# A change to a kernel

A Trainium2 kernel in Tile for eight cores. Each change is traced through the code before it is run; then its result is given, and at the end why.

## The inputs

From the reference program:

~~~python
D_MODEL = 1024
BATCH = 1
SEQ = 512
DEPTH = 1
CHUNK = 64
N_MEM = 256
EPS = 1e-6
NEG_INF = -1e30
N_NORMS = 6
BRANCH_DIM = D_MODEL // 2
N_BRANCH = 3
HEAD_DIM = 64
A_Q_HEADS = BRANCH_DIM // HEAD_DIM
A_KV_HEADS = 2
A_GROUP = A_Q_HEADS // A_KV_HEADS
A_Q_DIM = A_Q_HEADS * HEAD_DIM
A_KV_DIM = A_KV_HEADS * HEAD_DIM
WINDOW = 128
WINDOW_CHUNKS = WINDOW // CHUNK
ATT_BLOCK = 128
SGU_CHUNK = 128
SGU_GROUPS = 4
SGU_DIM = BRANCH_DIM
SGU_GROUP_DIM = SGU_DIM // SGU_GROUPS
POOL_WINDOWS = (2, 4, 8, 16)
POOL_GROUPS = 4
POOL_DIM = BRANCH_DIM
POOL_GROUP_DIM = POOL_DIM // POOL_GROUPS
IN_SIZES = (A_Q_DIM, A_KV_DIM, A_KV_DIM, SGU_DIM, SGU_DIM, POOL_DIM, N_BRANCH * D_MODEL)
IN_DIM = A_Q_DIM + 2 * A_KV_DIM + 2 * SGU_DIM + POOL_DIM + N_BRANCH * D_MODEL
MEM_HEADS = 4
MEM_HEAD_DIM = 128
MEM_DIM = MEM_HEADS * MEM_HEAD_DIM
D_FF = 4 * D_MODEL
kernel_name = "hybrid_gated_parallel_streaming_trunk"
_drawn_inputs = setup_float32
def setup_float32(seed: int = 0) -> dict:
    key = jax.random.key(0)
    ks = jax.random.split(key, 20)
    f32 = jnp.float32
    def dense(k, shape, fan_in):
        return jax.random.normal(k, shape, f32) * (fan_in ** -0.5)
    return {
        "x": jax.random.normal(ks[0], (BATCH, SEQ, D_MODEL), f32),
        "mem": jax.random.normal(ks[1], (BATCH, N_MEM, D_MODEL), f32),
        "g_norm": 1.0 + 0.1 * jax.random.normal(ks[2], (DEPTH, N_NORMS, D_MODEL), f32),
        "g_mem": 1.0 + 0.1 * jax.random.normal(ks[3], (DEPTH, D_MODEL), f32),
        "w_in": dense(ks[4], (DEPTH, D_MODEL, IN_DIM), D_MODEL),
        "attn_sinks": 0.5 * jax.random.normal(ks[5], (DEPTH, A_Q_HEADS), f32),
        "w_spatial": dense(ks[6], (DEPTH, SGU_GROUPS, SGU_CHUNK, SGU_CHUNK), SGU_CHUNK),
        "b_spatial": 1.0 + 0.1 * jax.random.normal(ks[7], (DEPTH, SGU_GROUPS, SGU_CHUNK), f32),
        "g_sgu": 1.0 + 0.1 * jax.random.normal(ks[8], (DEPTH, SGU_DIM), f32),
        "w_pool": dense(ks[9], (DEPTH, POOL_GROUPS, POOL_GROUP_DIM, POOL_GROUP_DIM), POOL_GROUP_DIM),
        "pool_scale": 1.0 + 0.1 * jax.random.normal(ks[10], (DEPTH, POOL_DIM), f32),
        "w_branch": dense(ks[11], (DEPTH, N_BRANCH, BRANCH_DIM, D_MODEL), BRANCH_DIM),
        "w_out": dense(ks[12], (DEPTH, D_MODEL, D_MODEL), D_MODEL),
        "w_q_mem": dense(ks[13], (DEPTH, D_MODEL, MEM_DIM), D_MODEL),
        "w_kv_mem": dense(ks[14], (DEPTH, D_MODEL, 2 * MEM_DIM), D_MODEL),
        "w_o_mem": dense(ks[15], (DEPTH, MEM_DIM, D_MODEL), MEM_DIM),
        "w_up": dense(ks[16], (DEPTH, D_MODEL, D_FF), D_MODEL),
        "w_down": dense(ks[17], (DEPTH, D_FF, D_MODEL), D_FF),
    }
def setup_float32(seed=0):
    import zlib
    import numpy as np
    out = dict(_drawn_inputs(seed))
    spreads = {}
    factors = {'attn_sinks': 23.983}
    for name, (base, spread) in spreads.items():
        noise = np.random.default_rng([zlib.crc32(name.encode()), seed]).standard_normal(out[name].shape)
        drawn = base * np.exp(spread * noise) if base else spread * noise
        out[name] = __import__('jax').numpy.asarray(drawn.astype(out[name].dtype))
    for name, factor in factors.items():
        out[name] = (out[name] * factor).astype(out[name].dtype)
    return out
def setup_inputs():
    return {k: jnp.asarray(v).astype(jnp.bfloat16) for k, v in setup_float32(0).items()}
~~~

## The kernel

This version passes the check below.

~~~python
import concourse.bass as bass
from concourse import mybir
A8 = ("core_a", "core_b", "hbm")
A4 = ("core_a", "core_b")
BF = mybir.dt.bfloat16
F32 = mybir.dt.float32
ACT = mybir.ActivationFunctionType
OP = mybir.AluOpType
AX = mybir.AxisListType
ENG = mybir.EngineType
G = [list(range(8))]
EPS = 1e-6
NEG = -1e30
def input_shard_spec():
    return {
        "attn_sinks": (None, A8),
        "w_spatial": (None, A4, None, None),
        "b_spatial": (None, A4, None),
        "g_sgu": (None, A8),
        "w_branch": (None, None, None, A8),
        "w_out": (None, A8, None),
        "w_kv_mem": (None, None, A8),
        "w_up": (None, None, A8),
        "w_down": (None, A8, None),
    }
def kernel(tc, ins, outs):
    nc = tc.nc
    with tc.sbuf_pool(name="sb", bufs=1) as sb, tc.sbuf_pool(name="wk", bufs=2) as wk, \
            tc.psum_pool(name="ps", bufs=5) as ps, tc.psum_pool(name="pt", bufs=2) as pt, \
            tc.psum_pool(name="pw", bufs=1) as pwp:
        xch = dict(
            sstA=sb.tile([128, 8, 4], F32, name="sstA", tag="sstA"),
            ycA=sb.tile([128, 8, 256], BF, name="ycA", tag="ycA"),
            ybA=sb.tile([128, 8, 256], BF, name="ybA", tag="ybA"),
            yaA=sb.tile([128, 8, 256], BF, name="yaA", tag="yaA"),
            kvA=sb.tile([128, 8, 256], BF, name="kvA", tag="kvA"),
            hfA=sb.tile([128, 8, 512], BF, name="hfA", tag="hfA"),
            eA0=sb.tile([128, 8, 256], BF, name="eA0", tag="eA0"),
            eA1=sb.tile([128, 8, 256], BF, name="eA1", tag="eA1"),
            dA0=sb.tile([128, 8, 256], BF, name="dA0", tag="dA0"),
            dA1=sb.tile([128, 8, 256], BF, name="dA1", tag="dA1"),
            oA=sb.tile([128, 8, 512], BF, name="oA", tag="oA"),
        )
        names = list(xch)
        with tc.collective(replica_groups=G, shared_outs=[t[:] for t in xch.values()], sems=len(names)) as cc:
            def exch(nm, src, **kw):
                dst, sem = xch[nm][:], cc.sems[names.index(nm)]
                inc = cc.remote_dma_broadcast_einops(dst, src, remote_sem=sem, **kw)
                cc.wait_inc(sem, inc, acquire=[dst])
            with tc.manual_schedule(engines={ENG.PE, ENG.Activation, ENG.DVE, ENG.Pool, ENG.SP}):
                body(tc, nc, ins, ins["x"][0], outs[0], sb, wk, ps, pt, pwp, xch, exch)
AG = "R p f -> S p R f"
def body(tc, nc, ins, x, out, sb, wk, ps, pt, pwp, xch, exch):
    te, ve, se, ge, sp = nc.tensor, nc.vector, nc.scalar, nc.gpsimd, nc.sync
    def T(shape, dt, name, tag=None):
        return sb.tile(shape, dt, name=name, tag=tag or name)
    def W(shape, dt, name, tag, bufs=None):
        return wk.tile(shape, dt, name=name, tag=tag, **({"bufs": bufs} if bufs else {}))
    def P(name, dt=F32, cols=512):
        return ps.tile([128, cols], dt, name=name, tag="mm")
    def PT(name, dt=BF, cols=1024):
        return pt.tile([128, cols], dt, name=name, tag="tr")
    def after(dma, inst):
        tc.add_manual_dep(dma.ins, inst.ins.name,
                          mybir.DependencyInfo(mybir.DependencyClass.Sync, mybir.DependencyReason.DATA), reason="pace")
        return dma
    xt = T([128, 4, 1024], BF, "xt", "b1")
    for i in range(4):
        sp.dma_start(out=xt[:, i, :], in_=x[i * 128:(i + 1) * 128, :])
    gv_in = T([128, 128], BF, "gv_in")
    se.dma_start(out=gv_in[0:48, :], in_=ins["g_norm"][0].rearrange("j (k p) -> (j k) p", p=128))
    se.dma_start(out=gv_in[48:52, :], in_=ins["pool_scale"][0].rearrange("(g p) -> g p", p=128))
    gmem = T([128, 8], BF, "gmem")
    pid = sp.partition_id()
    kvh = pid // 4
    win_v = ins["w_in"][0].rearrange("(k p) c -> p k c", p=128)
    wsv = T([128, 8, 64], BF, "wsv")
    wqk = T([128, 8, 128], BF, "wqk")
    wvc = T([128, 8, 128], BF, "wvc")
    wsu = T([128, 8, 64], BF, "wsu")
    wg = T([128, 8, 384], BF, "wg", "b3")
    def load_in(dst, col, n=64):
        return sp.dma_start(out=dst, in_=win_v[:, :, bass.ds(col, n)])
    load_in(wsv[:], pid * 64 + 1280)
    load_in(wqk[:, :, 0:64], pid * 64)
    load_in(wqk[:, :, 64:128], kvh * 64 + 512)
    load_in(wsu[:], pid * 64 + 768)
    load_in(wvc[:, :, 0:64], kvh * 64 + 640)
    load_in(wvc[:, :, 64:128], pid * 64 + 1792)
    for n in (2, 1):
        load_in(wg[:, :, n * 128:(n + 1) * 128], pid * 128 + (2304 + 1024 * n), 128)
    wpl = T([128, 4, 128], BF, "wpl")
    sp.dma_start(out=wpl[:], in_=ins["w_pool"][0].rearrange("g c d -> c g d"))
    wb = ins["w_branch"][0]
    wb2 = T([128, 4, 128], BF, "wb2")
    sp.dma_start(out=wb2[:], in_=wb[2].rearrange("(g c) d -> c g d", c=128))
    se.preload_act_table_set("exp_and_others")
    ident_f = T([128, 128], F32, "ident_f")
    ge.memset(ident_f[:], 0.0)
    ge.affine_select(out=ident_f[:], in_=ident_f[:], compare_op=OP.not_equal, fill=1.0, base=0,
                     pattern=[[-1, 128]], channel_multiplier=1)
    dts = T([128, 128], F32, "dts")
    ge.iota(dts[:], pattern=[[1, 128]], base=0, channel_multiplier=-1, allow_small_or_imprecise_dtypes=True)
    tp1 = T([128, 128], F32, "tp1")
    ge.iota(tp1[:], pattern=[[1, 128]], base=1, channel_multiplier=0, allow_small_or_imprecise_dtypes=True)
    sink = T([128, 1], BF, "sink")
    ge.dma_start(out=sink[:], in_=ins["attn_sinks"][0].partition_broadcast(128))
    mask = T([128, 2, 256], BF, "mask")
    ge.memset(mask[:], 0.0)
    ge.memset(mask[0:64, :, 192:256], NEG)
    ge.memset(mask[64:128, 1, 0:64], NEG)
    ge.memset(mask[:, 0, 0:128], NEG)
    gsgu = T([128, 64], BF, "gsgu")
    ge.dma_start(out=gsgu[:], in_=ins["g_sgu"][0].partition_broadcast(128))
    wsp = T([128, 128], BF, "wsp")
    ge.dma_start(out=wsp[:], in_=ins["w_spatial"][0, 0])
    bsp = T([1, 128], BF, "bsp")
    ge.dma_start(out=bsp[:], in_=ins["b_spatial"][0])
    ge.dma_start(out=gmem[:], in_=ins["g_mem"][0].rearrange("(p k) -> p k", k=8))
    wz = T([128, 512], BF, "wz")
    ve.memset(wz[:], 0.5)
    pwm = pwp.tile([128, 512], F32, name="pwm", tag="pwm")
    def warm(n, cols=512):
        for _ in range(n):
            te.matmul(pwm[:, 0:cols], wz[:, 0:128], wz[:, 0:cols], start=True, stop=True)
    warm(5)
    ones_f = T([128, 128], F32, "ones_f")
    ve.memset(ones_f[:], 1.0)
    nhalf = T([128, 4], F32, "nhalf")
    ve.memset(nhalf[:], -0.5)
    epst = T([128, 1], F32, "epst")
    ve.memset(epst[:], EPS)
    ones = T([1, 64], BF, "ones")
    ve.memset(ones[:], 1.0)
    wtab = T([128, 4, 2], F32, "wtab")
    for gi in range(4):
        ve.memset(wtab[:, gi, 0:1], float(2 << gi))
        ve.memset(wtab[:, gi, 1:2], 1.0 / (2 << gi))
    wsel = T([128, 2], F32, "wsel")
    ident = T([128, 128], BF, "ident")
    ve.tensor_copy(ident[:], ident_f[:])
    gcol = T([128, 52], F32, "gcol")
    def gc(j):
        return gcol[:, j * 8:j * 8 + 8]
    hT = T([128, 8, 512], BF, "hT", "b2")
    msx = T([128, 4], F32, "msx")
    rs = T([128, 4], F32, "rs")
    dg = T([128, 4, 128], F32, "dg")
    rsB = T([128, 512], F32, "rsB")
    psv = P("psv")
    prs = P("prs")
    def sq(i):
        junk = W([128, 1024], BF, f"jx{i}", "junk")
        se.activation(junk[:], xt[:, i, :], ACT.Square, scale=1.0 / 32, accum_out=msx[:, i:i + 1])
    def xT(i):
        tp = PT(f"tpx{i}")
        for k in range(8):
            te.transpose(tp[:, k * 128:(k + 1) * 128], xt[:, i, k * 128:(k + 1) * 128], ident[:])
        return tp
    def xev(i, tp, lo, hi):
        ve.tensor_tensor(out=hT[:, lo:hi, i * 128:(i + 1) * 128],
                         in0=tp[:, lo * 128:hi * 128].rearrange("p (k t) -> p k t", k=hi - lo),
                         in1=gc(0)[:, lo:hi].unsqueeze(2).broadcast_to([128, hi - lo, 128]), op=OP.mult)
    def row_factor(i):
        s2 = slice(i, i + 2)
        ge.tensor_scalar(out=msx[:, s2], in0=msx[:, s2], scalar1=EPS, scalar2=None, op0=OP.add)
        ge.tensor_tensor(out=rs[:, s2], in0=msx[:, s2], in1=nhalf[:, s2], op=OP.pow)
    def diag(eng, i):
        eng.tensor_scalar(out=dg[:, i, :], in0=ident_f[:], scalar1=rs[:, i:i + 1], scalar2=None, op0=OP.mult)
    def rsrow(i):
        te.matmul(prs[:, i * 128:i * 128 + 256], ones_f[:], dg[:, i:i + 2, :].rearrange("p i t -> p (i t)"), start=True, stop=True)
    def sv(i):
        for k in range(8):
            te.matmul(psv[:, i * 64:i * 64 + 64], hT[:, k, i * 128:(i + 1) * 128], wsv[:, k, :], start=k == 0, stop=k == 7)
    for i in range(4):
        tp = xT(i)
        if i == 0:
            tpg = PT("tpg")
            te.transpose(tpg[:, 0:52], gv_in[0:52, :], ident[0:52, 0:52])
            ve.tensor_copy(gcol[:], tpg[:, 0:52])
        sq(i)
        if i < 3:
            xev(i, tp, 0, 8)
        else:
            xev(i, tp, 0, 5)
            for k in range(5, 8):
                se.activation(hT[:, k, 384:512], tp[:, k * 128:(k + 1) * 128], ACT.Copy, scale=gcol[:, k:k + 1])
        if i == 1:
            row_factor(0)
            diag(ge, 0)
            diag(ge, 1)
    row_factor(2)
    for i in range(3):
        sv(i)
    rsrow(0)
    se.copy(rsB[:, 0:256], prs[:, 0:256])
    diag(ve, 2)
    diag(ve, 3)
    bandE = T([128, 128], BF, "bandE")
    bandD = T([128, 128], BF, "bandD")
    bandF = T([128, 128], BF, "bandF")
    tri = T([128, 128], F32, "tri")
    wm = T([128, 1], F32, "wm")
    tmpc = T([128, 128], F32, "tmpc")
    ge.tensor_copy(wsel[:], wtab[:, bass.ds(ge.partition_id() // 2, 1), :])
    ve.tensor_scalar(out=tri[:], in0=dts[:], scalar1=0.0, scalar2=None, op0=OP.is_ge)
    ve.scalar_tensor_tensor(out=tri[:], in0=dts[:], scalar=wsel[:, 0:1], in1=tri[:], op0=OP.is_lt, op1=OP.mult)
    ve.tensor_scalar(out=wm[:], in0=wsel[:, 0:1], scalar1=-128.0, scalar2=None, op0=OP.add)
    ve.scalar_tensor_tensor(out=bandD[:], in0=tri[:], scalar=wsel[:, 1:2], in1=ident_f[:], op0=OP.mult, op1=OP.subtract)
    ve.tensor_scalar(out=bandE[:], in0=dts[:], scalar1=wm[:], scalar2=wsel[:, 1:2], op0=OP.is_lt, op1=OP.mult)
    ve.tensor_scalar(out=tmpc[:], in0=tp1[:], scalar1=wsel[:, 0:1], scalar2=None, op0=OP.min)
    ve.reciprocal(tmpc[:], tmpc[:])
    ve.tensor_mul(tmpc[:], tmpc[:], tri[:])
    ve.tensor_sub(bandF[:], tmpc[:], ident_f[:])
    sv(3)
    pqk = P("pqk")
    for k in range(8):
        te.matmul(pqk[:], wqk[:, k, :], hT[:, k, :], start=k == 0, stop=k == 7)
    rsrow(2)
    svf = T([128, 4, 64], F32, "svf")
    for i in range(4):
        se.activation(svf[:, i, :], psv[:, i * 64:i * 64 + 64], ACT.Copy, scale=rs[:, i:i + 1])
    sv2 = T([128, 256], F32, "sv2")
    svv = svf[:].rearrange("p t c -> p (t c)")
    GC, GA = 0.7978845608028654, 0.044715 ** 0.5
    se.activation(sv2[:], svv, ACT.Square, scale=GA)
    qT = T([64, 512], BF, "qT")
    kT = T([64, 512], BF, "kT")
    se.copy(qT[:], pqk[0:64, :])
    ve.scalar_tensor_tensor(out=sv2[:], in0=sv2[:], scalar=1.0, in1=svv, op0=OP.add, op1=OP.mult)
    se.activation(sv2[:], sv2[:], ACT.Tanh, scale=GC)
    se.copy(rsB[:, 256:512], prs[:, 256:512])
    ve.tensor_mul(kT[:, 0:256], pqk[64:128, 0:256], rsB[64:128, 0:256])
    pss = [P(f"pss{i}") for i in range(2)]
    def scores(n):
        o = pss[n // 2][:, (n % 2) * 256:(n % 2) * 256 + 256]
        te.matmul(o, ident[:], mask[:, 0 if n == 0 else 1, :], start=True, stop=False)
        q = qT[:, n * 128:(n + 1) * 128]
        if n == 0:
            te.matmul(o[:, 128:256], q, kT[:, 0:128], start=False, stop=True)
        else:
            te.matmul(o, q, kT[:, (n - 1) * 128:(n + 1) * 128], start=False, stop=True)
    gv = T([128, 4, 64], F32, "gv")
    gvv = gv[:].rearrange("p t c -> p (t c)")
    gsq = T([128, 4, 64], F32, "gsq")
    sst = T([128, 4], F32, "sst")
    rs8 = T([128, 4], F32, "rs8")
    ve.tensor_scalar(out=rs8[:], in0=rs[:], scalar1=0.125, scalar2=None, op0=OP.mult)
    scores(0)
    scores(1)
    ve.tensor_mul(kT[:, 256:512], pqk[64:128, 256:512], rsB[64:128, 256:512])
    ve.scalar_tensor_tensor(out=gvv, in0=sv2[:], scalar=1.0, in1=svv, op0=OP.add, op1=OP.mult)
    scores(2)
    scores(3)
    pvc = P("pvc")
    for tt in range(4):
        for k in range(8):
            te.matmul(pvc[:, tt * 128:(tt + 1) * 128], hT[:, k, tt * 128:(tt + 1) * 128], wvc[:, k, :], start=k == 0, stop=k == 7)
    psu = P("psu")
    for k in range(8):
        for th in range(2):
            te.matmul(psu[64 * th:64 * th + 64, 0:256], wsu[:, k, :], hT[:, k, th * 256:th * 256 + 256],
                      start=k == 0, stop=k == 7)
    nsink = T([128, 1], F32, "nsink")
    ve.tensor_scalar(out=nsink[:], in0=sink[:], scalar1=-1.0, scalar2=None, op0=OP.mult)
    sinkf = T([128, 1], F32, "sinkf")
    ve.tensor_copy(sinkf[:], sink[:])
    mx = T([128, 4], F32, "mx")
    negm = T([128, 4], F32, "negm")
    pa = T([128, 4, 256], BF, "pa")
    sm = T([128, 4], F32, "sm")
    es = T([128, 4], F32, "es")
    rden = T([128, 4], F32, "rden")
    def softmax(i):
        s2 = slice(2 * i, 2 * i + 2)
        ve.tensor_reduce(out=mx[:, s2], in_=pss[i][:].rearrange("p (n k) -> p n k", n=2), axis=AX.X, op=OP.max)
        ve.tensor_mul(mx[:, s2], mx[:, s2], rs8[:, s2])
        ve.tensor_scalar(out=negm[:, s2], in0=mx[:, s2], scalar1=-1.0, scalar2=nsink[:], op0=OP.mult, op1=OP.min)
        for n in (2 * i, 2 * i + 1):
            se.activation(pa[:, n, :], pss[i][:, (n % 2) * 256:(n % 2) * 256 + 256], ACT.Exp,
                          scale=rs8[:, n:n + 1], bias=negm[:, n:n + 1], accum_out=sm[:, n:n + 1])
        se.activation(es[:, s2], negm[:, s2], ACT.Exp, bias=sinkf[:])
    softmax(0)
    ge.tensor_mul(gsq[:], gv[:], gv[:])
    ve.tensor_reduce(out=sst[:], in_=gsq[:], axis=AX.X, op=OP.add)
    exch("sstA", sst[:], repeat=AG)
    sstA = xch["sstA"]
    softmax(1)
    wg0 = load_in(wg[:, :, 0:128], pid * 128 + 2304, 128)
    wbd = T([128, 2, 8, 128], BF, "wbd")
    sp.dma_start(out=wbd[0:64], in_=wb[0:2].rearrange("b (r c) d -> c b r d", c=64))
    wos = T([128, 1024], BF, "wos")
    sp.dma_start(out=wos[:], in_=ins["w_out"][0])
    gsh = T([128, 64], BF, "gsh")
    ge.tensor_scalar(out=gsh[:], in0=gsgu[:], scalar1=0.5, scalar2=None, op0=OP.mult)
    gvg = T([128, 4, 64], F32, "gvg")
    ge.tensor_mul(gvg[:], gv[:], gsh[:].unsqueeze(1).broadcast_to([128, 4, 64]))
    vc = T([128, 4, 128], BF, "vc")
    suf = T([128, 256], F32, "suf")
    su2 = T([128, 256], F32, "su2")
    uT2 = T([128, 256], F32, "uT2")
    paT = T([128, 4, 2, 128], BF, "paT")
    paTf = paT[:].rearrange("p n k q -> p (n k q)")
    tpa = [PT(f"tpa{i}") for i in range(2)]
    pv_ = P("pv")
    ya = T([128, 256], BF, "ya")
    def vc_evac(i):
        ve.tensor_scalar(out=vc[:, i, :], in0=pvc[:, i * 128:(i + 1) * 128], scalar1=rs[:, i:i + 1], scalar2=None, op0=OP.mult)
    def softmax_scale(i):
        s2 = slice(2 * i, 2 * i + 2)
        ve.tensor_add(sm[:, s2], sm[:, s2], es[:, s2])
        ve.reciprocal(rden[:, s2], sm[:, s2])
        for n in (2 * i, 2 * i + 1):
            ve.tensor_scalar(out=pa[:, n, :], in0=pa[:, n, :], scalar1=rden[:, n:n + 1], scalar2=None, op0=OP.mult)
    def paT_mm(i):
        for n in (2 * i, 2 * i + 1):
            for kh in range(2):
                if n == 0 and kh == 0:
                    continue
                j = (n % 2) * 2 + kh
                te.transpose(tpa[i][:, j * 128:(j + 1) * 128], pa[:, n, kh * 128:(kh + 1) * 128], ident[:])
    def paT_evac(i):
        lo = 128 if i == 0 else 0
        return ve.tensor_copy(paTf[:, i * 512 + lo:i * 512 + 512], tpa[i][:, lo:512])
    def pvm(i):
        for n in (2 * i, 2 * i + 1):
            o = pv_[64 * i:64 * i + 64, (n % 2) * 128:(n % 2) * 128 + 128]
            if n:
                te.matmul(o, vc[:, n - 1, 0:64], paT[:, n, 0, :], start=True, stop=False)
            te.matmul(o, vc[:, n, 0:64], paT[:, n, 1, :], start=n == 0, stop=True)
    gth = T([128, 3, 512], F32, "gth")
    gate = T([128, 3, 512], BF, "gate")
    pgs = {}
    def gate_mm(n, lo=0, hi=8):
        if n not in pgs:
            pgs[n] = P(f"pg{n}")
        for k in range(lo, hi):
            te.matmul(pgs[n][:], wg[:, k, n * 128:(n + 1) * 128], hT[:, k, :], start=k == 0, stop=k == 7)
    def gate_act(n):
        ve.tensor_mul(gth[:, n, :], pgs[n][:], rsB[:])
        se.activation(gate[:, n, :], gth[:, n, :], ACT.Tanh, scale=0.5)
    wspT = T([128, 128], BF, "wspT")
    rsg = T([128, 4], F32, "rsg")
    rsg2 = T([128, 4], F32, "rsg2")
    vn = T([128, 4, 64], BF, "vn")
    vc_evac(0)
    vc_evac(1)
    softmax_scale(0)
    paT_mm(0)
    vc_evac(2)
    paT_evac(0)
    vc_evac(3)
    for th in range(2):
        hp = slice(64 * th, 64 * th + 64)
        ve.tensor_mul(suf[hp, :], psu[hp, 0:256], rsB[hp, th * 256:th * 256 + 256])
    se.activation(su2[:], suf[:], ACT.Square, scale=GA)
    pvm(0)
    softmax_scale(1)
    paT_mm(1)
    ve.tensor_reduce(out=rsg[:], in_=sstA[:].rearrange("p r f -> p f r"), axis=AX.X, op=OP.add)
    ve.tensor_scalar(out=rsg[:], in0=rsg[:], scalar1=0.25 / 512, scalar2=EPS, op0=OP.mult, op1=OP.add)
    ge.tensor_tensor(out=rsg2[:], in0=rsg[:], in1=nhalf[:], op=OP.pow)
    paT_evac(1)
    tps = PT("tps")
    te.transpose(tps[:, 0:128], wsp[:], ident[:])
    pvm(1)
    pp = P("pp")
    for n in range(4):
        o = pp[64 * (n // 2):64 * (n // 2) + 64, (n % 2) * 128:(n % 2) * 128 + 128]
        te.matmul(o, vc[:, n, 64:128], (bandF if n == 0 else bandD)[:], start=True, stop=n == 0)
        if n:
            te.matmul(o, vc[:, n - 1, 64:128], bandE[:], start=False, stop=True)
    se.copy(ya[:], pv_[:, 0:256])
    exch("yaA", ya[:], repeat=AG)
    yaA = xch["yaA"]
    yc = T([128, 256], BF, "yc")
    se.copy(yc[:], pp[:, 0:256])
    exch("ycA", yc[:], repeat=AG)
    ycA = xch["ycA"]
    ve.scalar_tensor_tensor(out=su2[:], in0=su2[:], scalar=1.0, in1=suf[:], op0=OP.add, op1=OP.mult)
    se.activation(su2[:], su2[:], ACT.Tanh, scale=GC)
    ve.tensor_copy(wspT[:], tps[:, 0:128])
    ve.memset(wspT[64:128, 0:64], 0.0)
    ve.tensor_mul(vn[:], gvg[:], rsg2[:].unsqueeze(2).broadcast_to([128, 4, 64]))
    ve.scalar_tensor_tensor(out=uT2[:], in0=su2[:], scalar=1.0, in1=suf[:], op0=OP.add, op1=OP.mult)
    gate_mm(2, 0, 4)
    psp = P("psp")
    for n in range(4):
        o = psp[64 * (n // 2):64 * (n // 2) + 64, (n % 2) * 128:(n % 2) * 128 + 128]
        te.matmul(o, ones[:], bsp[:], start=True, stop=False)
        te.matmul(o, vn[:, n, :], wspT[:], start=False, stop=True)
    gate_mm(2, 4, 8)
    yb = T([128, 256], BF, "yb")
    ve.scalar_tensor_tensor(out=yb[:], in0=psp[:, 0:256], scalar=0.5, in1=uT2[:], op0=OP.mult, op1=OP.mult)
    exch("ybA", yb[:], repeat=AG)
    ybA = xch["ybA"]
    gate_act(2)
    ve.tensor_mul(wb2[:], wb2[:], gcol[:, 48:52].unsqueeze(2).broadcast_to([128, 4, 128]))
    tpw = PT("tpw")
    for g in range(4):
        te.transpose(tpw[:, g * 128:(g + 1) * 128], wpl[:, g, :], ident[:])
    gate_mm(1)
    wplT = T([128, 4, 2, 2, 64], BF, "wplT")
    for cp in range(2):
        ve.tensor_copy(wplT[:, :, :, cp, :], tpw[:, 0:512].rearrange("p (g r c) -> p g r c", g=4, r=2))
    wpb = T([128, 8, 128], BF, "wpb")
    for hf in range(2):
        pw = P(f"pw{hf}")
        for q in range(4):
            R = hf * 4 + q
            te.matmul(pw[:, q * 128:(q + 1) * 128], wplT[:, R // 2, R % 2, :, :].rearrange("p a c -> p (a c)"),
                      wb2[:, R // 2, :], start=True, stop=True)
        se.copy(wpb[:, hf * 4:hf * 4 + 4, :].rearrange("p r d -> p (r d)"), pw[:])
    gate_act(1)
    gate_mm(0)
    gate_act(0)
    se.preload_act_table_set("natural_log_exp_and_others")
    ve.tensor_copy(wbd[64:128], wbd[0:64])
    mt_ = T([128, 2, 1024], BF, "mt")
    sp.dma_start(out=mt_[:], in_=ins["mem"][0].rearrange("(i p) c -> p i c", p=128))
    wkv = T([128, 8, 128], BF, "wkv")
    sp.dma_start(out=wkv[:], in_=ins["w_kv_mem"][0].rearrange("(p k) c -> p k c", k=8))
    xr = T([128, 512], BF, "xr")
    for h in range(2):
        sp.dma_start(out=xr[64 * h:64 * h + 64, :], in_=x[bass.ds(pid * 64, 64), h * 512:(h + 1) * 512])
    gb = [T([128, 512], BF, f"gb{j}") for j in range(3)]
    def load_gb(j):
        for h in range(2):
            sp.dma_start(out=gb[j][64 * h:64 * h + 64, :],
                         in_=ins["g_norm"][0, 2 * j + 1, h * 512:(h + 1) * 512].partition_broadcast(64))
    load_gb(0)
    mg = [T([128, 512], F32, f"mg{i}") for i in range(3)]
    mgb = T([128, 4, 8, 16], BF, "mgb")
    def branch(b, yA, w):
        pb = [P(f"pb{b}{th}") for th in range(2)]
        for R in range(8):
            for th in range(2):
                hp = slice(64 * th, 64 * th + 64)
                te.matmul(pb[th][:, 0:256], w[hp, R, :], yA[hp, R, :], start=R == 0, stop=R == 7)
        for th in range(2):
            sl = slice(th * 256, th * 256 + 256)
            ve.scalar_tensor_tensor(out=mg[b][:, sl], in0=gate[:, b, sl], scalar=1.0, in1=pb[th][:, 0:256],
                                    op0=OP.add, op1=OP.mult)
    branch(0, yaA, wbd[:, 0])
    branch(2, ycA, wpb)
    ve.tensor_add(mg[2][:], mg[0][:], mg[2][:])
    branch(1, ybA, wbd[:, 1])
    ve.tensor_tensor(out=mgb[:].rearrange("p q s j -> p s q j"),
                     in0=mg[1][:].rearrange("p (s q j) -> p s q j", s=8, q=4),
                     in1=mg[2][:].rearrange("p (s q j) -> p s q j", s=8, q=4), op=OP.add)
    def partial_out(nm, terms, dst, scale):
        dn = T([128, 2, 2, 4, 256], BF, f"dn{nm}", "b3")
        for c in range(2):
            for q in range(4):
                pd = P(f"pd{nm}{c}{q}")
                for h in range(2):
                    for m, (l, w) in enumerate(terms):
                        te.matmul(pd[:, h * 256:h * 256 + 256], l(q), w[:, h * 512 + c * 256:h * 512 + c * 256 + 256],
                                  start=m == 0, stop=m == len(terms) - 1)
                if q % 2:
                    last = se.activation(dn[:, c, :, q, :], pd[:].rearrange("p (h f) -> p h f", h=2), ACT.Copy, scale=scale)
                else:
                    ve.tensor_scalar(out=dn[:, c, :, q, :], in0=pd[:].rearrange("p (h f) -> p h f", h=2),
                                     scalar1=scale, scalar2=None, op0=OP.mult)
            exch(f"{dst}{c}", dn[:, c].rearrange("p h q f -> p (h q) f"), rearrange="R (S j) q f -> S (q j) R f")
        return last
    def sum_parts(nm, dst):
        pz = P(nm)
        for c in range(2):
            for R in range(8):
                te.matmul(pz[:, c * 256:c * 256 + 256], ident[:], xch[f"{dst}{c}"][:, R, :], start=R == 0, stop=R == 7)
        return pz
    ev = partial_out("y", [(lambda q: mgb[:, q].rearrange("p s j -> p (s j)"), wos)], "eA", 0.5)
    wq = T([128, 8, 512], BF, "wq", "b1")
    after(sp.dma_start(out=wq[:], in_=ins["w_q_mem"][0].rearrange("(k p) c -> p k c", p=128)), ev)
    wom = T([128, 4, 1024], BF, "wom")
    sp.dma_start(out=wom[:], in_=ins["w_o_mem"][0].rearrange("(k p) c -> p k c", p=128))
    load_gb(1)
    wup = T([128, 8, 512], BF, "wup")
    sp.dma_start(out=wup[:], in_=ins["w_up"][0].rearrange("(k p) c -> p k c", p=128))
    wdn = T([128, 4, 1024], BF, "wdn", "b2")
    sp.dma_start(out=wdn[:], in_=ins["w_down"][0].rearrange("(k p) c -> p k c", p=128))
    load_gb(2)
    msm = T([128, 2], F32, "msm")
    rsm = T([128, 2], F32, "rsm")
    mT = T([128, 8, 256], BF, "mT")
    dgm = T([128, 2, 128], F32, "dgm")
    for i in range(2):
        tp = PT(f"tpm{i}")
        mv = mt_[:, i, :].rearrange("t (p k) -> t k p", k=8)
        for k in range(8):
            te.transpose(tp[:, k * 128:(k + 1) * 128], mv[:, k, :], ident[:])
        ve.tensor_tensor(out=mT[:, :, i * 128:(i + 1) * 128], in0=tp[:].rearrange("p (k t) -> p k t", k=8),
                         in1=gmem[:].unsqueeze(2).broadcast_to([128, 8, 128]), op=OP.mult)
        junk = W([128, 1024], BF, f"jm{i}", "junk")
        se.activation(junk[:], mt_[:, i, :], ACT.Square, scale=1.0 / 32, accum_out=msm[:, i:i + 1])
    se.activation(rsm[:], msm[:], ACT.Ln, bias=epst[:])
    se.activation(rsm[:], rsm[:], ACT.Exp, scale=-0.5)
    pkv = P("pkv")
    for k in range(8):
        te.matmul(pkv[:, 0:256], wkv[:, k, :], mT[:, k, :], start=k == 0, stop=k == 7)
    for i in range(2):
        ge.tensor_scalar(out=dgm[:, i, :], in0=ident_f[:], scalar1=rsm[:, i:i + 1], scalar2=None, op0=OP.mult)
    te.matmul(pkv[:, 256:512], ones_f[:], dgm[:].rearrange("p i t -> p (i t)"), start=True, stop=True)
    rsmB = T([128, 256], F32, "rsmB")
    se.copy(rsmB[:], pkv[:, 256:512])
    kv = T([128, 256], BF, "kv")
    ve.tensor_mul(kv[:], pkv[:, 0:256], rsmB[:])
    exch("kvA", kv[:], repeat=AG)
    kvA = xch["kvA"]
    pairm = T([128, 128], F32, "pairm")
    ve.tensor_copy(pairm[:, 64:128], ident_f[:, 64:128])
    ve.tensor_copy(pairm[:, 0:64], ident_f[:, 64:128])
    ve.tensor_add(pairm[:, 0:64], pairm[:, 0:64], ident_f[:, 0:64])
    ve.tensor_copy(pairm[:, 64:128], pairm[:, 0:64])
    def rowproj(nm, lhs, w, nk):
        o = P(nm)
        for k in range(nk):
            for h in range(2):
                te.matmul(o[64 * h:64 * h + 64, :], lhs[:, k, :], w[:, k, h * 512:(h + 1) * 512],
                          start=k == 0, stop=k == nk - 1)
        return o
    def rstd(nm, src):
        junk = W([128, 512], BF, f"j{nm}", "junk5")
        ss = W([128, 1], F32, f"ss{nm}", "ssr")
        r = W([128, 1], F32, f"rs{nm}", "rsr")
        se.activation(junk[:], src, ACT.Square, accum_out=ss[:])
        pr = P(f"pr{nm}")
        te.matmul(pr[:, 0:1], pairm[:], ss[:], start=True, stop=True)
        se.activation(r[:], pr[:, 0:1], ACT.Ln, scale=1.0 / 1024, bias=epst[:])
        se.activation(r[:], r[:], ACT.Exp, scale=-0.5)
        return r
    def residual(nm, y, g, xin, dst):
        r = rstd(nm, y)
        t = W([128, 512], F32, f"t{nm}", "rt")
        ve.scalar_tensor_tensor(out=t[:], in0=y, scalar=r[:], in1=g[:], op0=OP.mult, op1=OP.mult)
        ve.tensor_add(dst[:], t[:], xin[:])
    def normT(nm, xin, gj, dst):
        r = rstd(nm, xin[:])
        hb = W([128, 512], BF, f"hb{nm}", "hb")
        ve.tensor_scalar(out=hb[:], in0=xin[:], scalar1=r[:], scalar2=None, op0=OP.mult)
        tp = PT(f"tp{nm}")
        for j in range(4):
            te.transpose(tp[:, j * 128:(j + 1) * 128], hb[:, j * 128:(j + 1) * 128], ident[:])
        ve.tensor_tensor(out=dst[:].rearrange("p (h j) t -> p j h t", h=2),
                         in0=tp[:, 0:512].rearrange("p (j h t) -> p j h t", j=4, h=2),
                         in1=gc(gj).rearrange("p (h j) -> p j h", h=2).unsqueeze(3).broadcast_to([128, 4, 2, 64]),
                         op=OP.mult)
    y1 = sum_parts("y1", "eA")
    x1 = T([128, 512], F32, "x1")
    residual("a", y1[:], gb[0], xr, x1)
    hmT = T([128, 8, 64], BF, "hmT")
    normT("b", x1, 2, hmT)
    pq = P("pq")
    for h in range(4):
        for k in range(8):
            te.matmul(pq[:, h * 64:(h + 1) * 64], wq[:, k, h * 128:(h + 1) * 128], hmT[:, k, :], start=k == 0, stop=k == 7)
    qm = T([128, 4, 64], BF, "qm")
    ve.tensor_copy(qm[:].rearrange("p h t -> p (h t)"), pq[:, 0:256])
    tpv = PT("tpv")
    for h in range(4):
        for m in range(2):
            j = h * 2 + m
            te.transpose(tpv[:, j * 128:(j + 1) * 128], kvA[:, 4 + h, m * 128:(m + 1) * 128], ident[:])
    vm = T([128, 4, 2, 128], BF, "vm")
    se.copy(vm[:].rearrange("p h m d -> p (h m d)"), tpv[:])
    pms = P("pms")
    for h in range(4):
        a, b = h // 2, h % 2
        te.matmul(pms[64 * a:64 * a + 64, b * 256:(b + 1) * 256], qm[:, h, :], kvA[:, h, :], start=True, stop=True)
    mm = T([128, 2], F32, "mm_")
    sc = 128.0 ** -0.5
    ve.tensor_reduce(out=mm[:], in_=pms[:].rearrange("p (b m) -> p b m", b=2), axis=AX.X, op=OP.max)
    ve.tensor_scalar(out=mm[:], in0=mm[:], scalar1=-sc, scalar2=None, op0=OP.mult)
    pm = T([128, 2, 256], BF, "pm")
    sms = T([128, 2], F32, "sms")
    rds = T([128, 2], F32, "rds")
    for b in range(2):
        se.activation(pm[:, b, :], pms[:, b * 256:(b + 1) * 256], ACT.Exp, scale=sc, bias=mm[:, b:b + 1], accum_out=sms[:, b:b + 1])
    ve.reciprocal(rds[:], sms[:])
    for b in range(2):
        ve.tensor_scalar(out=pm[:, b, :], in0=pm[:, b, :], scalar1=rds[:, b:b + 1], scalar2=None, op0=OP.mult)
    tpm = PT("tpm")
    for b in range(2):
        for m in range(2):
            j = b * 2 + m
            te.transpose(tpm[:, j * 128:(j + 1) * 128], pm[:, b, m * 128:(m + 1) * 128], ident[:])
    pmT = T([128, 2, 2, 2, 64], BF, "pmT")
    ve.tensor_copy(pmT[:].rearrange("p b m a t -> p (b m a t)"), tpm[:, 0:512])
    po = P("po")
    for h in range(4):
        a, b = h // 2, h % 2
        for m in range(2):
            te.matmul(po[:, h * 64:(h + 1) * 64], vm[:, h, m, :], pmT[:, b, m, a, :], start=m == 0, stop=m == 1)
    oT = T([128, 4, 64], BF, "oT")
    ve.tensor_copy(oT[:].rearrange("p h t -> p (h t)"), po[:, 0:256])
    ym = rowproj("ym", oT, wom, 4)
    x2 = T([128, 512], F32, "x2")
    residual("c", ym[:], gb[1], x1, x2)
    hfm = T([128, 8, 64], BF, "hfm")
    normT("d", x2, 4, hfm)
    exch("hfA", hfm[:].rearrange("p k t -> p (k t)"), repeat=AG)
    hfA = xch["hfA"][:].rearrange("p r (k t) -> p r k t", k=8)
    ht = T([128, 4, 4, 8, 16], BF, "ht")
    for m in range(4):
        pu = P(f"pu{m}")
        for k in range(8):
            te.matmul(pu[:].rearrange("p (r t) -> p r t", r=8), wup[:, k, m * 128:(m + 1) * 128], hfA[:, :, k, :],
                      start=k == 0, stop=k == 7)
        rl = W([128, 512], BF, f"rl{m}", "rl")
        se.activation(rl[:], pu[:], ACT.Relu)
        ve.tensor_mul(ht[:, m].rearrange("p q s j -> p s q j"), rl[:].rearrange("p (s q j) -> p s q j", s=8, q=4),
                      rl[:].rearrange("p (s q j) -> p s q j", s=8, q=4))
    partial_out("f", [(lambda q, m=m: ht[:, m, q].rearrange("p s j -> p (s j)"), wdn[:, m]) for m in range(4)], "dA", 1.0)
    pz = sum_parts("pz", "dA")
    xo = T([128, 512], BF, "xo")
    residual("e", pz[:], gb[2], x2, xo)
    exch("oA", xo[:], repeat=AG)
    oA = xch["oA"]
    ov = out[0].rearrange("(r t) (h f) -> h t r f", r=8, h=2)
    for h in range(2):
        (sp, se)[h].dma_start(out=ov[h], in_=oA[64 * h:64 * h + 64, :, :])
~~~

## The check

Each version is built for the chip and then run in the instruction-level simulator with its race detector on. The run must end, and the outputs must be finite and agree with the reference within bounds. A version can fail by a data race, a semaphore race, a deadlock, NaN or inf, wrong values, a read of memory that it has not written, or a refusal by the build. The simulator fills memory that was never written with NaN and refuses most reads of bytes that still belong to an earlier tile. Tile gives a tile its slot at its first write; tiles of one tag take their slots in the order in which the code first writes them, while other ready work may be reordered; a deadlock over slots is found when the kernel is built.

## Change 1, to the kernel above

~~~diff
--- before.py
+++ after.py
@@ -34,7 +34,8 @@
             ybA=sb.tile([128, 8, 256], BF, name="ybA", tag="ybA"),
             yaA=sb.tile([128, 8, 256], BF, name="yaA", tag="yaA"),
             kvA=sb.tile([128, 8, 256], BF, name="kvA", tag="kvA"),
-            hfA=sb.tile([128, 8, 512], BF, name="hfA", tag="hfA"),
+            hfA0=sb.tile([128, 8, 256], BF, name="hfA0", tag="hfA0"),
+            hfA1=sb.tile([128, 8, 256], BF, name="hfA1", tag="hfA1"),
             eA0=sb.tile([128, 8, 256], BF, name="eA0", tag="eA0"),
             eA1=sb.tile([128, 8, 256], BF, name="eA1", tag="eA1"),
             dA0=sb.tile([128, 8, 256], BF, name="dA0", tag="dA0"),
@@ -157,6 +158,11 @@
         for k in range(8):
             te.transpose(tp[:, k * 128:(k + 1) * 128], xt[:, i, k * 128:(k + 1) * 128], ident[:])
         return tp
+    def xT3():
+        tp, tpb = PT("tpx3"), P("tpx3b", BF, 1024)
+        for k in (5, 6, 7, 0, 1, 2, 3, 4):
+            te.transpose((tp if k < 5 else tpb)[:, k * 128:(k + 1) * 128], xt[:, 3, k * 128:(k + 1) * 128], ident[:])
+        return tp, tpb
     def xev(i, tp, lo, hi):
         ve.tensor_tensor(out=hT[:, lo:hi, i * 128:(i + 1) * 128],
                          in0=tp[:, lo * 128:hi * 128].rearrange("p (k t) -> p k t", k=hi - lo),
@@ -173,7 +179,7 @@
         for k in range(8):
             te.matmul(psv[:, i * 64:i * 64 + 64], hT[:, k, i * 128:(i + 1) * 128], wsv[:, k, :], start=k == 0, stop=k == 7)
     for i in range(4):
-        tp = xT(i)
+        tp = xT(i) if i < 3 else xT3()
         if i == 0:
             tpg = PT("tpg")
             te.transpose(tpg[:, 0:52], gv_in[0:52, :], ident[0:52, 0:52])
@@ -182,9 +188,9 @@
         if i < 3:
             xev(i, tp, 0, 8)
         else:
-            xev(i, tp, 0, 5)
+            xev(i, tp[0], 0, 5)
             for k in range(5, 8):
-                se.activation(hT[:, k, 384:512], tp[:, k * 128:(k + 1) * 128], ACT.Copy, scale=gcol[:, k:k + 1])
+                se.activation(hT[:, k, 384:512], tp[1][:, k * 128:(k + 1) * 128], ACT.Copy, scale=gcol[:, k:k + 1])
         if i == 1:
             row_factor(0)
             diag(ge, 0)
@@ -203,15 +209,15 @@
     wm = T([128, 1], F32, "wm")
     tmpc = T([128, 128], F32, "tmpc")
     ge.tensor_copy(wsel[:], wtab[:, bass.ds(ge.partition_id() // 2, 1), :])
-    ve.tensor_scalar(out=tri[:], in0=dts[:], scalar1=0.0, scalar2=None, op0=OP.is_ge)
-    ve.scalar_tensor_tensor(out=tri[:], in0=dts[:], scalar=wsel[:, 0:1], in1=tri[:], op0=OP.is_lt, op1=OP.mult)
-    ve.tensor_scalar(out=wm[:], in0=wsel[:, 0:1], scalar1=-128.0, scalar2=None, op0=OP.add)
-    ve.scalar_tensor_tensor(out=bandD[:], in0=tri[:], scalar=wsel[:, 1:2], in1=ident_f[:], op0=OP.mult, op1=OP.subtract)
-    ve.tensor_scalar(out=bandE[:], in0=dts[:], scalar1=wm[:], scalar2=wsel[:, 1:2], op0=OP.is_lt, op1=OP.mult)
-    ve.tensor_scalar(out=tmpc[:], in0=tp1[:], scalar1=wsel[:, 0:1], scalar2=None, op0=OP.min)
+    ge.tensor_scalar(out=tri[:], in0=dts[:], scalar1=0.0, scalar2=None, op0=OP.is_ge)
+    ge.scalar_tensor_tensor(out=tri[:], in0=dts[:], scalar=wsel[:, 0:1], in1=tri[:], op0=OP.is_lt, op1=OP.mult)
+    ge.tensor_scalar(out=wm[:], in0=wsel[:, 0:1], scalar1=-128.0, scalar2=None, op0=OP.add)
+    ge.scalar_tensor_tensor(out=bandD[:], in0=tri[:], scalar=wsel[:, 1:2], in1=ident_f[:], op0=OP.mult, op1=OP.subtract)
+    ge.tensor_scalar(out=bandE[:], in0=dts[:], scalar1=wm[:], scalar2=wsel[:, 1:2], op0=OP.is_lt, op1=OP.mult)
+    ge.tensor_scalar(out=tmpc[:], in0=tp1[:], scalar1=wsel[:, 0:1], scalar2=None, op0=OP.min)
     ve.reciprocal(tmpc[:], tmpc[:])
-    ve.tensor_mul(tmpc[:], tmpc[:], tri[:])
-    ve.tensor_sub(bandF[:], tmpc[:], ident_f[:])
+    ge.tensor_mul(tmpc[:], tmpc[:], tri[:])
+    ge.tensor_sub(bandF[:], tmpc[:], ident_f[:])
     sv(3)
     pqk = P("pqk")
     for k in range(8):
@@ -228,8 +234,8 @@
     kT = T([64, 512], BF, "kT")
     se.copy(qT[:], pqk[0:64, :])
     ve.scalar_tensor_tensor(out=sv2[:], in0=sv2[:], scalar=1.0, in1=svv, op0=OP.add, op1=OP.mult)
+    se.copy(rsB[:, 256:512], prs[:, 256:512])
     se.activation(sv2[:], sv2[:], ACT.Tanh, scale=GC)
-    se.copy(rsB[:, 256:512], prs[:, 256:512])
     ve.tensor_mul(kT[:, 0:256], pqk[64:128, 0:256], rsB[64:128, 0:256])
     pss = [P(f"pss{i}") for i in range(2)]
     def scores(n):
@@ -256,11 +262,6 @@
     for tt in range(4):
         for k in range(8):
             te.matmul(pvc[:, tt * 128:(tt + 1) * 128], hT[:, k, tt * 128:(tt + 1) * 128], wvc[:, k, :], start=k == 0, stop=k == 7)
-    psu = P("psu")
-    for k in range(8):
-        for th in range(2):
-            te.matmul(psu[64 * th:64 * th + 64, 0:256], wsu[:, k, :], hT[:, k, th * 256:th * 256 + 256],
-                      start=k == 0, stop=k == 7)
     nsink = T([128, 1], F32, "nsink")
     ve.tensor_scalar(out=nsink[:], in0=sink[:], scalar1=-1.0, scalar2=None, op0=OP.mult)
     sinkf = T([128, 1], F32, "sinkf")
@@ -343,27 +344,33 @@
     rsg = T([128, 4], F32, "rsg")
     rsg2 = T([128, 4], F32, "rsg2")
     vn = T([128, 4, 64], BF, "vn")
+    softmax_scale(0)
+    paT_mm(0)
     vc_evac(0)
     vc_evac(1)
-    softmax_scale(0)
-    paT_mm(0)
-    vc_evac(2)
     paT_evac(0)
-    vc_evac(3)
-    for th in range(2):
-        hp = slice(64 * th, 64 * th + 64)
-        ve.tensor_mul(suf[hp, :], psu[hp, 0:256], rsB[hp, th * 256:th * 256 + 256])
-    se.activation(su2[:], suf[:], ACT.Square, scale=GA)
+    psu = P("psu")
+    for k in range(8):
+        for th in range(2):
+            te.matmul(psu[64 * th:64 * th + 64, 0:256], wsu[:, k, :], hT[:, k, th * 256:th * 256 + 256],
+                      start=k == 0, stop=k == 7)
+    softmax_scale(1)
     pvm(0)
-    softmax_scale(1)
     paT_mm(1)
     ve.tensor_reduce(out=rsg[:], in_=sstA[:].rearrange("p r f -> p f r"), axis=AX.X, op=OP.add)
     ve.tensor_scalar(out=rsg[:], in0=rsg[:], scalar1=0.25 / 512, scalar2=EPS, op0=OP.mult, op1=OP.add)
     ge.tensor_tensor(out=rsg2[:], in0=rsg[:], in1=nhalf[:], op=OP.pow)
+    ge.tensor_copy(wbd[64:128], wbd[0:64])
+    ge.tensor_mul(wb2[:], wb2[:], gcol[:, 48:52].unsqueeze(2).broadcast_to([128, 4, 128]))
+    vc_evac(2)
+    vc_evac(3)
     paT_evac(1)
     tps = PT("tps")
     te.transpose(tps[:, 0:128], wsp[:], ident[:])
     pvm(1)
+    for th in range(2):
+        hp = slice(64 * th, 64 * th + 64)
+        ve.tensor_mul(suf[hp, :], psu[hp, 0:256], rsB[hp, th * 256:th * 256 + 256])
     pp = P("pp")
     for n in range(4):
         o = pp[64 * (n // 2):64 * (n // 2) + 64, (n % 2) * 128:(n % 2) * 128 + 128]
@@ -374,6 +381,7 @@
     exch("yaA", ya[:], repeat=AG)
     yaA = xch["yaA"]
     yc = T([128, 256], BF, "yc")
+    se.activation(su2[:], suf[:], ACT.Square, scale=GA)
     se.copy(yc[:], pp[:, 0:256])
     exch("ycA", yc[:], repeat=AG)
     ycA = xch["ycA"]
@@ -383,26 +391,39 @@
     ve.memset(wspT[64:128, 0:64], 0.0)
     ve.tensor_mul(vn[:], gvg[:], rsg2[:].unsqueeze(2).broadcast_to([128, 4, 64]))
     ve.scalar_tensor_tensor(out=uT2[:], in0=su2[:], scalar=1.0, in1=suf[:], op0=OP.add, op1=OP.mult)
-    gate_mm(2, 0, 4)
+    gate_mm(0, 0, 4)
     psp = P("psp")
     for n in range(4):
         o = psp[64 * (n // 2):64 * (n // 2) + 64, (n % 2) * 128:(n % 2) * 128 + 128]
         te.matmul(o, ones[:], bsp[:], start=True, stop=False)
         te.matmul(o, vn[:, n, :], wspT[:], start=False, stop=True)
-    gate_mm(2, 4, 8)
+    gate_mm(0, 4, 8)
     yb = T([128, 256], BF, "yb")
     ve.scalar_tensor_tensor(out=yb[:], in0=psp[:, 0:256], scalar=0.5, in1=uT2[:], op0=OP.mult, op1=OP.mult)
     exch("ybA", yb[:], repeat=AG)
     ybA = xch["ybA"]
-    gate_act(2)
-    ve.tensor_mul(wb2[:], wb2[:], gcol[:, 48:52].unsqueeze(2).broadcast_to([128, 4, 128]))
+    gate_act(0)
     tpw = PT("tpw")
     for g in range(4):
         te.transpose(tpw[:, g * 128:(g + 1) * 128], wpl[:, g, :], ident[:])
-    gate_mm(1)
+    gate_mm(2)
     wplT = T([128, 4, 2, 2, 64], BF, "wplT")
     for cp in range(2):
-        ve.tensor_copy(wplT[:, :, :, cp, :], tpw[:, 0:512].rearrange("p (g r c) -> p g r c", g=4, r=2))
+        se.copy(wplT[:, :, :, cp, :], tpw[:, 0:512].rearrange("p (g r c) -> p g r c", g=4, r=2))
+    gate_act(2)
+    mg = [T([128, 512], BF, f"mg{i}") for i in range(3)]
+    mgb = T([128, 512], BF, "mgb")
+    def branch(b, yA, w):
+        pb = [P(f"pb{b}{th}") for th in range(2)]
+        for R in range(8):
+            for th in range(2):
+                hp = slice(64 * th, 64 * th + 64)
+                te.matmul(pb[th][:, 0:256], w[hp, R, :], yA[hp, R, :], start=R == 0, stop=R == 7)
+        for th in range(2):
+            sl = slice(th * 256, th * 256 + 256)
+            ve.scalar_tensor_tensor(out=mg[b][:, sl], in0=gate[:, b, sl], scalar=1.0, in1=pb[th][:, 0:256],
+                                    op0=OP.add, op1=OP.mult)
+    branch(0, yaA, wbd[:, 0])
     wpb = T([128, 8, 128], BF, "wpb")
     for hf in range(2):
         pw = P(f"pw{hf}")
@@ -411,11 +432,13 @@
             te.matmul(pw[:, q * 128:(q + 1) * 128], wplT[:, R // 2, R % 2, :, :].rearrange("p a c -> p (a c)"),
                       wb2[:, R // 2, :], start=True, stop=True)
         se.copy(wpb[:, hf * 4:hf * 4 + 4, :].rearrange("p r d -> p (r d)"), pw[:])
+    gate_mm(1)
     gate_act(1)
-    gate_mm(0)
-    gate_act(0)
+    branch(2, ycA, wpb)
+    ve.tensor_add(mg[2][:], mg[0][:], mg[2][:])
     se.preload_act_table_set("natural_log_exp_and_others")
-    ve.tensor_copy(wbd[64:128], wbd[0:64])
+    branch(1, ybA, wbd[:, 1])
+    ve.tensor_add(mgb[:], mg[1][:], mg[2][:])
     mt_ = T([128, 2, 1024], BF, "mt")
     sp.dma_start(out=mt_[:], in_=ins["mem"][0].rearrange("(i p) c -> p i c", p=128))
     wkv = T([128, 8, 128], BF, "wkv")
@@ -429,25 +452,6 @@
             sp.dma_start(out=gb[j][64 * h:64 * h + 64, :],
                          in_=ins["g_norm"][0, 2 * j + 1, h * 512:(h + 1) * 512].partition_broadcast(64))
     load_gb(0)
-    mg = [T([128, 512], F32, f"mg{i}") for i in range(3)]
-    mgb = T([128, 4, 8, 16], BF, "mgb")
-    def branch(b, yA, w):
-        pb = [P(f"pb{b}{th}") for th in range(2)]
-        for R in range(8):
-            for th in range(2):
-                hp = slice(64 * th, 64 * th + 64)
-                te.matmul(pb[th][:, 0:256], w[hp, R, :], yA[hp, R, :], start=R == 0, stop=R == 7)
-        for th in range(2):
-            sl = slice(th * 256, th * 256 + 256)
-            ve.scalar_tensor_tensor(out=mg[b][:, sl], in0=gate[:, b, sl], scalar=1.0, in1=pb[th][:, 0:256],
-                                    op0=OP.add, op1=OP.mult)
-    branch(0, yaA, wbd[:, 0])
-    branch(2, ycA, wpb)
-    ve.tensor_add(mg[2][:], mg[0][:], mg[2][:])
-    branch(1, ybA, wbd[:, 1])
-    ve.tensor_tensor(out=mgb[:].rearrange("p q s j -> p s q j"),
-                     in0=mg[1][:].rearrange("p (s q j) -> p s q j", s=8, q=4),
-                     in1=mg[2][:].rearrange("p (s q j) -> p s q j", s=8, q=4), op=OP.add)
     def partial_out(nm, terms, dst, scale):
         dn = T([128, 2, 2, 4, 256], BF, f"dn{nm}", "b3")
         for c in range(2):
@@ -470,7 +474,7 @@
             for R in range(8):
                 te.matmul(pz[:, c * 256:c * 256 + 256], ident[:], xch[f"{dst}{c}"][:, R, :], start=R == 0, stop=R == 7)
         return pz
-    ev = partial_out("y", [(lambda q: mgb[:, q].rearrange("p s j -> p (s j)"), wos)], "eA", 0.5)
+    ev = partial_out("y", [(lambda q: mgb[:].rearrange("p (s q j) -> p q s j", s=8, q=4)[:, q], wos)], "eA", 0.5)
     wq = T([128, 8, 512], BF, "wq", "b1")
     after(sp.dma_start(out=wq[:], in_=ins["w_q_mem"][0].rearrange("(k p) c -> p k c", p=128)), ev)
     wom = T([128, 4, 1024], BF, "wom")
@@ -496,6 +500,7 @@
         se.activation(junk[:], mt_[:, i, :], ACT.Square, scale=1.0 / 32, accum_out=msm[:, i:i + 1])
     se.activation(rsm[:], msm[:], ACT.Ln, bias=epst[:])
     se.activation(rsm[:], rsm[:], ACT.Exp, scale=-0.5)
+    y1 = sum_parts("y1", "eA")
     pkv = P("pkv")
     for k in range(8):
         te.matmul(pkv[:, 0:256], wkv[:, k, :], mT[:, k, :], start=k == 0, stop=k == 7)
@@ -535,18 +540,19 @@
         t = W([128, 512], F32, f"t{nm}", "rt")
         ve.scalar_tensor_tensor(out=t[:], in0=y, scalar=r[:], in1=g[:], op0=OP.mult, op1=OP.mult)
         ve.tensor_add(dst[:], t[:], xin[:])
-    def normT(nm, xin, gj, dst):
+    def normT(nm, xin, gj, dst, each=None):
         r = rstd(nm, xin[:])
         hb = W([128, 512], BF, f"hb{nm}", "hb")
         ve.tensor_scalar(out=hb[:], in0=xin[:], scalar1=r[:], scalar2=None, op0=OP.mult)
         tp = PT(f"tp{nm}")
         for j in range(4):
             te.transpose(tp[:, j * 128:(j + 1) * 128], hb[:, j * 128:(j + 1) * 128], ident[:])
-        ve.tensor_tensor(out=dst[:].rearrange("p (h j) t -> p j h t", h=2),
-                         in0=tp[:, 0:512].rearrange("p (j h t) -> p j h t", j=4, h=2),
-                         in1=gc(gj).rearrange("p (h j) -> p j h", h=2).unsqueeze(3).broadcast_to([128, 4, 2, 64]),
-                         op=OP.mult)
-    y1 = sum_parts("y1", "eA")
+        for h in range(2):
+            ve.tensor_tensor(out=dst[:, 4 * h:4 * h + 4, :],
+                             in0=tp[:, 0:512].rearrange("p (j h t) -> p h j t", j=4, h=2)[:, h],
+                             in1=gc(gj)[:, 4 * h:4 * h + 4].unsqueeze(2).broadcast_to([128, 4, 64]), op=OP.mult)
+            if each:
+                each(h)
     x1 = T([128, 512], F32, "x1")
     residual("a", y1[:], gb[0], xr, x1)
     hmT = T([128, 8, 64], BF, "hmT")
@@ -598,17 +604,20 @@
     x2 = T([128, 512], F32, "x2")
     residual("c", ym[:], gb[1], x1, x2)
     hfm = T([128, 8, 64], BF, "hfm")
-    normT("d", x2, 4, hfm)
-    exch("hfA", hfm[:].rearrange("p k t -> p (k t)"), repeat=AG)
-    hfA = xch["hfA"][:].rearrange("p r (k t) -> p r k t", k=8)
+    normT("d", x2, 4, hfm, lambda h: exch(f"hfA{h}", hfm[:, 4 * h:4 * h + 4, :].rearrange("p k t -> p (k t)"), repeat=AG))
     ht = T([128, 4, 4, 8, 16], BF, "ht")
+    pu = [P(f"pu{m}") for m in range(4)]
+    def up(m, h):
+        hfA = xch[f"hfA{h}"][:].rearrange("p r (k t) -> p r k t", k=4)
+        for k in range(4):
+            te.matmul(pu[m][:].rearrange("p (r t) -> p r t", r=8), wup[:, 4 * h + k, m * 128:(m + 1) * 128], hfA[:, :, k, :],
+                      start=h == 0 and k == 0, stop=h == 1 and k == 3)
     for m in range(4):
-        pu = P(f"pu{m}")
-        for k in range(8):
-            te.matmul(pu[:].rearrange("p (r t) -> p r t", r=8), wup[:, k, m * 128:(m + 1) * 128], hfA[:, :, k, :],
-                      start=k == 0, stop=k == 7)
+        up(m, 0)
+    for m in range(4):
+        up(m, 1)
         rl = W([128, 512], BF, f"rl{m}", "rl")
-        se.activation(rl[:], pu[:], ACT.Relu)
+        se.activation(rl[:], pu[m][:], ACT.Relu)
         ve.tensor_mul(ht[:, m].rearrange("p q s j -> p s q j"), rl[:].rearrange("p (s q j) -> p s q j", s=8, q=4),
                       rl[:].rearrange("p (s q j) -> p s q j", s=8, q=4))
     partial_out("f", [(lambda q, m=m: ht[:, m, q].rearrange("p s j -> p (s j)"), wdn[:, m]) for m in range(4)], "dA", 1.0)
~~~

### Trace

1. The hunks in order.
 - `hfA` [128,8,512] becomes `hfA0`/`hfA1` [128,8,256]; `names` grows from 11 to 12, and so does `sems=len(names)`.
 - `xT3` splits the fourth x transpose over a "tr" tile and an "mm" tile `tpx3b`; `xev` and the ACT evacuation take `tp[0]` and `tp[1]`.
 - The band arithmetic moves to Pool, except the reciprocal.
 - The second `rsB` copy moves before the Tanh.
 - `psu` moves after `paT_evac(0)`; softmax scaling and `vc` evacuations change places; the `wbd` duplicate and the `wb2` scaling move to Pool; the `suf` products and the `su2` Square move later.
 - Gate order 2,1,0 becomes 0,2,1; `wplT` copies go to ACT; `mg` becomes bf16; `mgb` is [128,512]; the branches interleave.
 - The stationary operand for "y" becomes a strided view of `mgb`.
 - `y1` is summed before `pkv`.
 - `normT` writes halves with a callback; `pu` becomes four live tiles.

2. Exchange buffers. `exch(f"hfA{h}", ...)` gives `hfA0` and `hfA1`, both keys of `xch`. The source is `hfm[:, 4h:4h+4, :]`, 4×64 = 256 columns; the destination takes 8×256 through `AG`, the same shape as `yaA`. Could one semaphore meet two sends? `names.index(nm)` gives each name its own, and each name is sent once. SBUF use is equal: 8 KiB against 2×4 KiB.

3. `tpx3b` is [128,1024] bf16, 2048 bytes, one bank. Slices 5, 6, 7 go to `tpb` at columns 640 to 1024, and ACT reads exactly `tp[1]` columns k*128 for k=5..7. Slices 0..4 go to `tp`, and `xev(i, tp[0], 0, 5)` reads 0 to 640. Every byte read has been written. The transposes never accumulate, so flags are no issue.

4. "mm" slots, five banks, by first write: `tpx3b`, `psv`, `prs`, `pqk`, `pss0`, then `pss1`. Does `pss1` wait on something behind it? It takes `tpx3b`'s slot, read by three ACT copies in the x loop, before the scores. `pvc` takes `psv`'s slot, released by the four `svf` activations. `psu` can take `prs`'s slot, last read by the `rsB[:, 256:512]` copy. `pv` takes `pqk`'s, last read by the second `kT` product, well before `pvm(0)`. `pp` and `pg0` take `pss0` and `pss1`, read by the two softmaxes. `psp` needs `pvc` (read through `vc_evac(3)`) or `psu` (the `suf` products); both are on DVE ahead of anything that needs `psp`. No cycle.

5. The same count later: `pg2`, `pb00`, `pb01`, `pw0`, `pw1`, `pg1`, `pb20`, `pb21`, `pb10`, `pb11`. Each pair's readers are issued directly after it. For `pb00`, DVE needs `gate[:, 0]`, written by `gate_act(0)` earlier; `gate[:, 2]` and `gate[:, 1]` likewise precede their branches. `y1` then holds one bank through `pkv` and `pra`: three at most. At the end four `pu` are live and the fifth slot serves the first `pd`; `ym` and `prd` are finished before. It fits.

6. "tr" slots, two: `tpa0`, `tpa1`, `tps`, `tpw`. `tps` waits for `paT_evac(0)`, `tpw` for `paT_evac(1)`, both on DVE before any DVE instruction needing `tps`. Closed.

7. DVE and PE around softmax. `pvm(0)` reads `vc` 0 and 1 and `paT` of n=0,1, written by `vc_evac(0)`, `vc_evac(1)`, `paT_evac(0)`. `pvm(1)` reads `vc` 1, 2, 3, written before `paT_evac(1)`. `pp` reads `vc` 0..3. `su2` Square follows the `suf` products and precedes the DVE `su2` update. All producers are earlier in code.

8. Pool band work. `tri`, `wm`, `bandD`, `bandE`, `tmpc` and `bandF` use only SBUF operands, so the PSUM prohibition does not bite. `ve.reciprocal(tmpc[:])` waits on Pool and Pool's `tensor_mul` waits on DVE; the chain is one way through Pool's earlier `row_factor(2)`, which needs ACT's squares only. Is `ge.scalar_tensor_tensor` accepted on Pool? The Trainium skill does not say; pointer scalars on `ge.tensor_scalar` already occur in `dgm`. That point stays a residual risk.

9. Pool copies. `ge.tensor_copy(wbd[64:128], wbd[0:64])` reads partitions 0 to 63 and writes 64 to 127. The GPSIMD page of the Trainium skill says core k owns partitions 16k to 16k+15 for ordinary work, and it warns that program order does not order the cores. Here the source comes from an SP DMA, not from a Pool instruction, and Tile inserts waits. Whether a shifted start is accepted on Pool is not stated. `wb2` and `gcol[:, 48:52]` are SBUF and long written; `wpb` reads `wb2` afterwards.

10. `mgb` view. `p (s q j) -> p q s j` with s=8, q=4, j=16, then `[:, q]`, gives [128,8,16] with strides 64 and 1. At q=0 the columns are 0..15, 64..79, ..., 448..463; at q=3 they start at 48. Element (s,j) is token s*64+q*16+j, the same as the earlier `mgb[:, q]` held. That is 128 stationary columns, and dim 0 remains the partition. The destination order (S j) is unchanged. The skill names no rule against a two-step stationary pattern. The bf16 `mg` adds rounding of about 2^-9, on the scale of the rounding `mgb` already had.

11. `normT`. `tp` column j*128+h*64+t holds channel h*512+j*128+p, so k=4h+j. The new write is `dst[:, 4h:4h+4, :]` from `p h j t`, with gains `gc(gj)[:, 4h:4h+4]`: same pairing. `up(m, h)` multiplies `wup[:, 4h+k]` with `hfA{h}` block k. `start` is true only at h=0,k=0 and `stop` at h=1,k=3. The four open groups sit in four different banks, so the PSUM page's rule that a second `first_mm` clears an open group's bits in its bank is not met. The second half of `hfm` is written while the first is sent; the ranges 0..3 and 4..7 are disjoint.

12. `y1` early: PE waits for `eA0` and `eA1`, whose sends depend only on `partial_out`. `kvA` is sent later by every core in the same order, and nothing before `eA` needs it. The `b3` tag: `dny` follows `gate_mm(1)`, the last reader of `wg`; `wdn` on `b2` likewise follows the last `hT` reader.

13. Weighing: slots, order, indices and accumulation groups close. The riskiest new access is the strided `mgb` stationary operand, closed on values by the token mapping in step 10; the remaining doubt is a refusal of the new Pool instructions or that operand. A pass is expected.

Verdict before the run: it passes the check (chance of passing: 77 in 100).

### Result

The version was refused by the build.

~~~text
ValueError: I-313: Engine Pool is invalid for TensorScalarPtr instruction. Must be DVE. A scalar_tensor_tensor runs only on the Vector engine (DVE), and the compiler refuses the program. Use nc.vector.scalar_tensor_tensor
~~~

## Why change 1 failed

Another version passed the same check. Against the failing version (the hunks that bear on the fault; 3 others are left out):

~~~diff
--- before.py
+++ after.py
@@ -210,9 +210,12 @@
     tmpc = T([128, 128], F32, "tmpc")
     ge.tensor_copy(wsel[:], wtab[:, bass.ds(ge.partition_id() // 2, 1), :])
     ge.tensor_scalar(out=tri[:], in0=dts[:], scalar1=0.0, scalar2=None, op0=OP.is_ge)
-    ge.scalar_tensor_tensor(out=tri[:], in0=dts[:], scalar=wsel[:, 0:1], in1=tri[:], op0=OP.is_lt, op1=OP.mult)
+    tmpd = T([128, 128], F32, "tmpd")
+    ge.tensor_scalar(out=tmpd[:], in0=dts[:], scalar1=wsel[:, 0:1], scalar2=None, op0=OP.is_lt)
+    ge.tensor_mul(tri[:], tri[:], tmpd[:])
     ge.tensor_scalar(out=wm[:], in0=wsel[:, 0:1], scalar1=-128.0, scalar2=None, op0=OP.add)
-    ge.scalar_tensor_tensor(out=bandD[:], in0=tri[:], scalar=wsel[:, 1:2], in1=ident_f[:], op0=OP.mult, op1=OP.subtract)
+    ge.tensor_scalar(out=tmpd[:], in0=tri[:], scalar1=wsel[:, 1:2], scalar2=None, op0=OP.mult)
+    ge.tensor_sub(bandD[:], tmpd[:], ident_f[:])
     ge.tensor_scalar(out=bandE[:], in0=dts[:], scalar1=wm[:], scalar2=wsel[:, 1:2], op0=OP.is_lt, op1=OP.mult)
     ge.tensor_scalar(out=tmpc[:], in0=tp1[:], scalar1=wsel[:, 0:1], scalar2=None, op0=OP.min)
     ve.reciprocal(tmpc[:], tmpc[:])
~~~

The message rejects a `scalar_tensor_tensor` issued on Pool: "Engine Pool is invalid for TensorScalarPtr instruction. Must be DVE". Change 1 turned two such lines from `ve` to `ge`: the one that writes `tri` with `op0=OP.is_lt, op1=OP.mult`, and the one that writes `bandD` with `op0=OP.mult, op1=OP.subtract`. The message does not say which of the two it met; likely the `tri` line, which comes first. Each takes two SBUF tensors and a [128,1] scalar from `wsel`, so neither placement, shape nor order matters. The engine alone decides. The rule comes from the message. In the kernel before the change both lines were `ve.scalar_tensor_tensor`, and that engine choice protected them.

The repair keeps the work on Pool but splits each line. `tmpd` receives `dts < wsel[:, 0:1]` through `ge.tensor_scalar`, and `ge.tensor_mul(tri[:], tri[:], tmpd[:])` multiplies it in. Then `tmpd` receives `tri` times `wsel[:, 1:2]`, and `ge.tensor_sub(bandD[:], tmpd[:], ident_f[:])` finishes. The arithmetic is the same, and `bandD` is rounded to bf16 only at its write, as before. Both forbidden instructions are gone, so this is a cure and not a silenced check. A per-partition scalar on Pool is not what was refused: the passing version still issues `ge.tensor_scalar` with `wsel` and `wm`.

On a chip. The build refuses this version, so no program exists and nothing reaches a chip.

The trace in hindsight. Step 8 reached the right line and asked "Is `ge.scalar_tensor_tensor` accepted on Pool?", then left it with "That point stays a residual risk". Step 13 counted it among the remaining doubts and still forecast a pass. The step leaned on "pointer scalars on `ge.tensor_scalar` already occur in `dgm`", but that is a different instruction: one tensor input, not two plus a scalar.

The printed kernel before the change gave a warning. Its Pool arithmetic is `tensor_scalar`, `tensor_tensor`, `tensor_mul`, `tensor_copy`, `memset`, `affine_select` and `iota`; every one of its `scalar_tensor_tensor` lines goes to `ve`. That does not prove the rule, but it left the new form with no support, and two lines depended on it. An unsupported instruction that is certain to be built should have outweighed the other doubts.

Step 9's partition-shifted copy and step 10's strided stationary operand are not settled by this message. The slot counts of steps 4 to 6 stand on a recount. Step 8 is also loose where it says that `row_factor(2)` needs "ACT's squares only": it reads `nhalf` as well, which `ve.memset(nhalf[:], -0.5)` writes. That DVE line comes long before, so no cycle follows and the refusal does not turn on it.

To carry over. When a change moves Vector instructions to Pool, check each instruction kind separately against what Pool accepts: a `tensor_scalar` with a per-partition scalar on Pool does not license a `scalar_tensor_tensor` there, which the build allows only on DVE.
